# A change to a kernel

A Trainium2 kernel in Tile. Each change is traced through the code before it is run; then its result is given, and at the end why.

## The inputs

From the reference program:

~~~python
D_MODEL = 2048
BATCH = 1
SEQ = 512
DEPTH = 2
D_MIX = D_MODEL
CONV_W = D_MIX // 4
CONV_K = 3
SB_HEADS = 8
SB_HD = 128
SB_W = SB_HEADS * SB_HD
SB_BLOCK = 128
GLA_HEADS = 4
GLA_W = D_MIX - CONV_W - SB_W
GLA_DV = GLA_W // GLA_HEADS
GLA_DK = GLA_DV // 2
GLA_LR = 16
GLA_TAU = 16.0
GLA_CHUNK = 64
EPS = 1e-6
IN_SPLITS = (CONV_W,) * 4 + (SB_W,) * 4 + (GLA_HEADS * GLA_DK,) * 2 + (GLA_W,) * 2 + (GLA_LR,)
N_IN = sum(IN_SPLITS)
kernel_name = "hybrid_conv_stickbreak_gla_parallel"
_drawn_inputs = setup_inputs
def setup_inputs(seed: int = 0) -> dict:
    key = jax.random.key(seed)
    ks = jax.random.split(key, 12)
    f32 = jnp.float32
    n = lambda k, shape: jax.random.normal(k, shape, f32)
    x = n(ks[0], (BATCH, SEQ, D_MODEL))
    norm_g = 1.0 + 0.02 * n(ks[1], (DEPTH, D_MODEL))
    w_in = n(ks[2], (DEPTH, D_MODEL, N_IN)) * D_MODEL ** -0.5
    conv_w = n(ks[3], (DEPTH, CONV_K, CONV_W)) * CONV_K ** -0.5
    conv_b = 0.02 * n(ks[4], (DEPTH, CONV_W))
    sb_qn_g = 1.0 + 0.02 * n(ks[5], (DEPTH, SB_HD))
    sb_kn_g = 1.0 + 0.02 * n(ks[6], (DEPTH, SB_HD))
    gla_w_up = n(ks[7], (DEPTH, GLA_LR, GLA_HEADS * GLA_DK)) * GLA_LR ** -0.5
    gla_b_up = 0.02 * n(ks[8], (DEPTH, GLA_HEADS * GLA_DK))
    gla_on_g = 1.0 + 0.02 * n(ks[9], (DEPTH, GLA_DV))
    w_out = n(ks[10], (DEPTH, D_MIX, D_MODEL)) * (D_MIX ** -0.5) * 0.5
    return {"x": x, "norm_g": norm_g, "w_in": w_in, "conv_w": conv_w, "conv_b": conv_b,
            "sb_qn_g": sb_qn_g, "sb_kn_g": sb_kn_g, "gla_w_up": gla_w_up, "gla_b_up": gla_b_up,
            "gla_on_g": gla_on_g, "w_out": w_out}
def setup_inputs(seed=0):
    import zlib
    import numpy as np
    out = dict(_drawn_inputs(seed))
    spreads = {}
    factors = {'norm_g': 4.135,
     'conv_b': 26.472,
     'sb_qn_g': 35.278,
     'sb_kn_g': 35.661,
     'gla_b_up': 63.602,
     'gla_on_g': 64.0}
    for name, (base, spread) in spreads.items():
        noise = np.random.default_rng([zlib.crc32(name.encode()), seed]).standard_normal(out[name].shape)
        drawn = base * np.exp(spread * noise) if base else spread * noise
        out[name] = __import__('jax').numpy.asarray(drawn.astype(out[name].dtype))
    for name, factor in factors.items():
        out[name] = (out[name] * factor).astype(out[name].dtype)
    return out
~~~

## The kernel

This version passes the check below. Parts that the changes do not touch are left out, as marked.

~~~python
import concourse.bass as bass
import concourse.tile as tile
from concourse import bass_isa, mybir
from concourse._compat import with_exitstack
F32 = mybir.dt.float32
F16 = mybir.dt.float16
BF16 = mybir.dt.bfloat16
I32 = mybir.dt.int32
U8 = mybir.dt.uint8
AF = mybir.ActivationFunctionType
ALU = mybir.AluOpType
AX = mybir.AxisListType
LNEXP = "natural_log_exp_and_others"
PSUM = bass.MemoryType.PSUM
DRAM = bass.MemoryType.DRAM
P = 128
EPS = 1e-6
TAU = 16.0
XBITS = 8.0
RED = bass_isa.ReduceOp
CV_H, CV_B, CV_C, CV_G = 0, 512, 1024, 1536
SB_Q, SB_K, SB_V, SB_G = 2048, 3072, 4096, 5120
GL_Q, GL_K, GL_V, GL_G, GL_LR = 6144, 6400, 6656, 7168, 7680
QUICK = ((3, 4, 6), (3, 4, 5, 6))
CHUNKS = ((((3, 0), (2, 512)), (3, 2)), (((0, 0), (1, 128)), (0, 1)))
@with_exitstack
def hybrid_trunk(ctx, tc, x, norm_g, w_in, conv_w, conv_b, sb_qn_g, sb_kn_g,
                 gla_w_up, gla_b_up, gla_on_g, w_out, out):
    nc = tc.nc
    V, S, G, T = nc.vector, nc.scalar, nc.gpsimd, nc.tensor
    depth, D = norm_g.shape
    seq = x.shape[1]
    KT = D // P
    NT = seq // P
    HK = KT // 2
    GW = 256
    LR = 16
    GX = GW + LR
    NG = D // GW
    const = ctx.enter_context(tc.tile_pool(name="const", bufs=1))
    stage = ctx.enter_context(tc.tile_pool(name="stage", bufs=2))
    wpool = ctx.enter_context(tc.tile_pool(name="wpool", bufs=3))
    big = ctx.enter_context(tc.tile_pool(name="big", bufs=4))
    work = ctx.enter_context(tc.tile_pool(name="work", bufs=2))
    small = ctx.enter_context(tc.tile_pool(name="small", bufs=2))
    psp = ctx.enter_context(tc.tile_pool(name="psp", bufs=3, space=PSUM))
    psz = ctx.enter_context(tc.tile_pool(name="psz", bufs=2, space=PSUM))
    psm = ctx.enter_context(tc.tile_pool(name="psm", bufs=1, space=PSUM))
    dram = ctx.enter_context(tc.tile_pool(name="dram", bufs=1, space=DRAM))
    uid = [0]
    def nm(s):
        uid[0] += 1
        return f"{s}_{uid[0]}"
    def sm(n, tag, bufs=None):
        return small.tile([P, n], F32, tag=tag, name=nm(tag), bufs=bufs)
    def wk(shape, tag, bufs=None, dt=F32):
        return work.tile(shape, dt, tag=tag, name=nm(tag), bufs=bufs)
    def newbig(tag, shape, dt):
        return big.tile(shape, dt, tag="big", name=nm(tag))
    def bank(pool, tag):
        return pool.tile([P, 512], F32, tag=tag, name=nm("ps" + tag))
    def bank2():
        return psz.tile([P, 2, 512], F32, tag="z", name=nm("psz"))
    S.preload_act_table_set(LNEXP)
    xin = x.rearrange("b s d -> (b s) d")
    xs = dram.tile([seq, D], F32, tag="xs", name="xs")
    xt = [newbig("x", [P, 2, D], F32) for _ in range(2)]
    def xload(t):
        nc.sync.dma_start(xt[t // 2][:, t % 2, :], xin[t * P:(t + 1) * P, :])
    grow = wk([4, D // 4], "e")
    nc.sync.dma_start(grow, norm_g[0].rearrange("(r c) -> r c", r=4))
    ngr = const.tile([P, depth, KT], F32, tag="ngr", name="ngr")
    S.dma_start(ngr, norm_g.rearrange("l (p k) -> p l k", k=KT))
    xload(0)
    order = tc.manual_schedule(engines={mybir.EngineType.DVE, mybir.EngineType.Activation})
    order.__enter__()
    ones = const.tile([P, 1], F32, tag="ones", name="ones")
    V.memset(ones, 1.0)
    epst = const.tile([P, 1], F32, tag="epst", name="epst")
# ... lines 80 to 88 left out
    ident = const.tile([P, P], F32, tag="ident", name="ident")
    V.tensor_scalar(ident, colno, pno, None, ALU.is_equal)
    LEV = [64, 32, 16, 8, 4, 2, 1, 0]
    masks = const.tile([P, len(LEV), P], U8, tag="masks", name="masks")
    def make_masks():
        bits = wk([P, 2, P], "e", dt=I32)
        V.tensor_copy(bits[:, 0, :], colno)
        V.tensor_copy(bits[:, 1, :], pno.to_broadcast([P, P]))
        V.tensor_tensor(bits[:, 0, :], bits[:, 0, :], bits[:, 1, :], ALU.bitwise_xor)
        far = bits[:, 1, :].bitcast(F32)
        V.tensor_copy(far, bits[:, 0, :])
        V.tensor_scalar(bits[:, 1, :], bits[:, 1, :], 0x7F800000, None, ALU.bitwise_and)
        for li, h in enumerate(LEV):
            V.tensor_scalar(masks[:, li, :], far, float(h), None, ALU.is_equal)
    avg = const.tile([P, 1], F32, tag="avg", name="avg")
    G.memset(avg, 1.0 / P)
    HT = P // 2
    def gains(l):
        gb = [wk([P, D // 2], "g") for _ in range(2)]
        for h in range(2):
            S.dma_start(gb[h], norm_g[l, h * (D // 2):(h + 1) * (D // 2)].partition_broadcast(P))
        return gb
    NP = depth * (12 + 4 + 1 + 1 + 2 + 1)
# ... lines 112 to 126 left out
    par = const.tile([P, NP], F32, tag="par", name="par")
    def pcol(k, i):
        return par[:, base[k] + i:base[k] + i + 1]
    def allmax(src, n, tag):
        gm = sm(n, tag + "gm")
        G.partition_all_reduce(gm, src, P, RED.absmax)
        return gm
    def pow2(dst, m, lift, tag):
        c = sm(dst.shape[-1], tag + "pc")
        V.tensor_scalar(c, m, 2.0 ** -90, None, ALU.max)
        V.tensor_scalar(c.bitcast(I32), c.bitcast(I32), 0x7F800000, None, ALU.bitwise_and)
        V.tensor_scalar(dst, c, 2.0 ** lift, None, ALU.mult)
    def rsqrt(dst, src, scale, n, tag):
        r0 = sm(n, tag + "r0")
        S.activation(r0, src, AF.Ln, scale=scale, bias=epst)
        S.activation(r0, r0, AF.Exp, scale=-0.5)
        m = sm(n, tag + "rm")
        V.tensor_scalar(m, src, scale, EPS, ALU.mult, ALU.add)
        t = sm(n, tag + "rt")
        V.scalar_tensor_tensor(t, r0, -0.5, r0, ALU.mult, ALU.mult)
        V.tensor_tensor(t, t, m, ALU.mult)
        V.scalar_tensor_tensor(dst, t, 1.5, r0, ALU.add, ALU.mult)
    identb = const.tile([P, P], BF16, tag="identb", name="identb")
# ... lines 150 to 152 left out
    def gain_bits(i):
        S.activation(g3[:, i, :], grow, AF.Copy)
        if i < 2:
            V.tensor_tensor(grow, grow, g3[:, i, :], ALU.subtract)
    gps_ = [bank2(), bank2()]
    def spread(h):
        for a in range(2):
            r = 2 * h + a
            for i in range(3):
                T.matmul(gps_[h][:, a, :], identb[:4, r:r + 1].to_broadcast([4, P]), g3[:, i, :], start=i == 0,
                         stop=i == 2)
    def gain_copy(h):
        gb.append(wk([P, D // 2], "g"))
        S.activation(gb[h], gps_[h].rearrange("p a c -> p (a c)"), AF.Copy)
    xun = const.tile([P, depth], F32, tag="xun", name="xun")
    kg = const.tile([P, depth, P], F32, tag="kg", name="kg")
    zun = const.tile([P, depth], F32, tag="zun", name="zun")
    nzun = const.tile([P, depth], F32, tag="nzun", name="nzun")
    nbu = const.tile([P, depth, 2], F32, tag="nbu", name="nbu")
    onmax = const.tile([P, depth], F32, tag="onmax", name="onmax")
    gmx = sm(depth, "gmx")
    gain_bits(0)
    V.tensor_reduce(gmx, ngr, AX.X, ALU.max, apply_absolute_value=True)
# ... lines 176 to 186 left out
    xsc = const.tile([P, depth], F32, tag="xsc", name="xsc")
# ... lines 188 to 190 left out
    cmask = const.tile([P, P], BF16, tag="cmask", name="cmask")
    V.tensor_scalar(cmask, colno, pno, -1e30, ALU.is_ge, ALU.mult)
    after = const.tile([P, P], BF16, tag="after", name="after")
# ... lines 194 to 199 left out
            V.tensor_reduce(onmax[:, l:l + 1], pcol("on", l), AX.X, ALU.max, apply_absolute_value=True)
# ... lines 201 to 225 left out
        for gi in range(NG):
# ... lines 227 to 232 left out
    def load(i):
        with tc.high_priority():
            load_(i)
    staged, whole, peak, scales = {}, {}, {}, {}
    def junk(n):
        return wk([P, HK * GX], "junk", 1, dt=U8)[:, :n]
    def fetch(i):
        l, src, cols = specs[i]
        staged[i] = st = []
        whole[i] = stage.tile([P, KT, GX], F32, tag="st", name=nm("st"))
# ... lines 243 to 251 left out
    def wmax(i, h):
        n = sum(c[1] for c in specs[i][2])
        if h == 0:
            peak[i] = sm(2, "wm")
        S.activation(junk(HK * n).rearrange("p (k n) -> p k n", k=HK), staged[i][h][:, :, :n], AF.Square,
                     accum_out=peak[i][:, h:h + 1])
    def wscale(i):
# ... lines 259 to 276 left out
        u = sm(1, "wu", bufs=6)
        V.tensor_tensor(u, p2, mixun[l] if src is w_out else xun[:, l:l + 1], ALU.mult)
        loaded[i] = ([], u)
        scales[i] = sc
    def wpeak0(part):
        if part == 0:
            peak[0] = sm(3, "wm0")
        if part < 2:
            ks = slice(0, HK) if part == 0 else slice(HK // 2, HK)
            n = (ks.stop - ks.start) * GW
            S.activation(junk(n).rearrange("p (k n) -> p k n", n=GW), staged[0][part][:, ks, :GW], AF.Square,
                         accum_out=peak[0][:, part:part + 1])
        else:
            V.tensor_reduce(peak[0][:, 2:3], staged[0][1][:, :HK // 2, :GW], AX.XY, ALU.max,
                            apply_absolute_value=True)
    def whi0(h, q, eng):
        if q == 0:
            wh = wpool.tile([P, HK, GX], F16, tag="wh", name=nm("wh"))
            wl = wpool.tile([P, HK, GX], F16, tag="wl", name=nm("wl"))
            loaded[0][0].append((wh, wl))
        wh = loaded[0][0][h][0]
        ks = slice(q * (HK // 2), (q + 1) * (HK // 2))
        if eng is S:
            S.activation(wh[:, ks, :GW], staged[0][h][:, ks, :GW], AF.Copy, scale=scales[0])
        else:
            V.tensor_scalar(wh[:, ks, :GW], staged[0][h][:, ks, :GW], scales[0], None, ALU.mult)
    lasthi = {}
    def whi(i, h):
        n = sum(c[1] for c in specs[i][2])
        wh = wpool.tile([P, HK, GX], F16, tag="wh", name=nm("wh"))
        wl = wpool.tile([P, HK, GX], F16, tag="wl", name=nm("wl"))
        lasthi[i] = S.activation(wh[:, :, :n], staged[i][h][:, :, :n], AF.Copy, scale=scales[i])
        loaded[i][0].append((wh, wl))
    def wlo(i, h):
        n = sum(c[1] for c in specs[i][2])
        wh, wl = loaded[i][0][h]
        V.scalar_tensor_tensor(wl[:, :, :n], staged[i][h][:, :, :n], scales[i], wh[:, :, :n], ALU.mult, ALU.subtract)
    def load_(i):
        with tc.issue_after(lasthi[i - 1].ins):
            for h in range(2):
                wmax(i, h)
        wscale(i)
        if i in quick:
            wsums(i)
            return
        for h in range(2):
            whi(i, h)
            wlo(i, h)
    def wsums(i):
        sc = scales[i]
        b11, b12, b21, b22 = (whole[i][:, r::2, c * P:(c + 1) * P] for r in range(2) for c in range(2))
        room = []
        def split(b):
            if not room:
                if len(loaded[i][0]) < 6:
                    a = [wpool.tile([P, HK, GX], F16, tag=t, name=nm(t)).rearrange("p k c -> p (k c)")
                         for t in ("wh", "wl")]
                    room.extend([p_[:, n * HK * P:(n + 1) * HK * P] for p_ in a] for n in range(2))
                else:
                    room.append([wk([P, HK * P], t, dt=F16) for t in ("e", "ga")])
            h_, l_ = (a.rearrange("p (k c) -> p k c", c=P) for a in room.pop(0))
            hi = S.activation(h_, b, AF.Copy, scale=sc)
            V.scalar_tensor_tensor(l_, b, sc, h_, ALU.mult, ALU.subtract)
            loaded[i][0].append((h_, l_))
            return hi
        split(b11)
        split(b22)
        V.tensor_tensor(b22, b12, b22, ALU.add)
        V.tensor_tensor(b12, b11, b12, ALU.add)
        V.tensor_tensor(b11, b11, b22, ALU.add)
        split(b11)
        lasthi[i] = split(b22)
        split(b21)
        split(b12)
        V.tensor_tensor(b21, b11, b21, ALU.add)
        split(b21)
    def weights():
        i = cursor[0]
        cursor[0] += 1
        if i + 2 < len(specs):
            with tc.high_priority():
                fetch(i + 2)
        if i and i + 1 < len(specs):
            load(i + 1)
        return loaded.pop(i)
    fetch(0)
    for t in range(1, NT):
        xload(t)
    fetch(1)
    for dst, ap in rows:
        nc.sync.dma_start(dst, ap)
    ssq = sm(NT * NG, "ssq").rearrange("p (t g) -> p t g", g=NG)
    xscale = {}
    def xnorm(l, t):
        tot = ssq[:, t, 0:1]
        if l:
            tot = sm(1, "xtot")
            V.tensor_reduce(tot, ssq[:, t, :], AX.X, ALU.add)
        rstd = sm(1, "xrstd")
        rsqrt(rstd, tot, 1.0 / D, 1, "x")
        rs_ = sm(1, "xrs")
        V.tensor_tensor(rs_, rstd, xsc[:, l:l + 1], ALU.mult)
        xscale[t] = rs_
    def xgain(t, h):
        xv = xt[t // 2][:, t % 2, h * (D // 2):(h + 1) * (D // 2)]
        V.scalar_tensor_tensor(xv, xv, xscale[t], gb[h], ALU.mult, ALU.mult)
    xps = {}
    def xhigh(t, h, dst):
        xv = xt[t // 2][:, t % 2, :]
        xps[t, h] = ps = bank2().rearrange("p a (k c) -> p (a k) c", c=P)
        for i in range(HK):
            k = h * HK + i
            T.matmul(ps[:, i, :], xv[:, k * P:(k + 1) * P], ident, start=i % 4 == 0, stop=True, is_transpose=True,
                     skip_group_check=True)
        S.activation(dst[0][:, t, h * HK:(h + 1) * HK, :], ps, AF.Copy)
    def xlow(t, h, dst, on_pe):
        ps = xps.pop((t, h))
        xh, xl = (a[:, t, h * HK:(h + 1) * HK, :] for a in dst)
        if not on_pe:
            V.tensor_tensor(xl, ps, xh, ALU.subtract)
            return
        for i in range(0, HK, 4):
            T.matmul(ps[:, i:i + 4, :], negi, xh[:, i:i + 4, :], start=False, stop=True, skip_group_check=True)
        S.activation(xl, ps, AF.Copy)
    def xprep(l, t, dst):
        xnorm(l, t)
        for h in range(2):
            xgain(t, h)
            if t >= NT // 2:
                xhigh(t, h, dst)
                xlow(t, h, dst, False)
                continue
            xv = xt[t // 2][:, t % 2, h * (D // 2):(h + 1) * (D // 2)]
            parts = wk([P, 2, D // 2], *((("raw", 1), ("qp", 1))[h] if t else ("th", 2)), F16)
            S.activation(parts[:, 0], xv, AF.Copy)
            V.tensor_tensor(parts[:, 1], xv, parts[:, 0], ALU.subtract)
            for i in range(2):
                nc.sync.dma_start_transpose(dst[i][:, t, h * HK:(h + 1) * HK, :], parts[:, i])
    def halves(tag):
        return [newbig(tag, [P, NT, KT, P], F16) for _ in range(2)]
    mix = halves("x")
    def xsquare(t):
        S.activation(junk(D), xt[t // 2][:, t % 2, :], AF.Square, accum_out=ssq[:, t, 0:1])
# ... lines 420 to 445 left out
    xsquare(2)
    xlow(1, 0, mix, False)
    xlow(1, 1, mix, False)
    xnorm(0, 2)
    xgain(2, 0)
# ... lines 451 to 457 left out
    xgain(3, 1)
    xlow(2, 0, mix, False)
    xlow(2, 1, mix, False)
    wmax(1, 1)
    wscale(1)
    xhigh(3, 0, mix)
    xhigh(3, 1, mix)
    whi(1, 0)
    xlow(3, 0, mix, False)
    xlow(3, 1, mix, False)
    wlo(1, 0)
    whi(1, 1)
    wlo(1, 1)
    make_masks()
    order.__exit__(None, None, None)
    for l in range(depth):
        last = l == depth - 1
        xh, xl = mix
        def project_cols():
            w, u = weights()
            ps = [bank(psp, "p") for _ in range(2)]
            for h in range(2):
                wh, wl = w[h]
                for c, o in enumerate(ps):
                    cs = slice(c * P, (c + 1) * P)
                    for kk in range(HK):
                        k = h * HK + kk
                        st_ = (h == 0 and kk == 0)
                        en = (h == 1 and kk == HK - 1)
                        T.matmul(o, wh[:, kk, cs], xh[:, :, k, :], start=st_, stop=False)
                        T.matmul(o, wh[:, kk, cs], xl[:, :, k, :], start=False, stop=False)
                        T.matmul(o, wl[:, kk, cs], xh[:, :, k, :], start=False, stop=en)
            return ps, u
        def tok_mm(o, ah, al, w, t, k, n, st_, en):
            wh, wl = w[k // HK]
            kk = k % HK
            T.matmul(o, ah[:, t, k, :], wh[:, kk, :n], start=st_, stop=False, skip_group_check=True)
            T.matmul(o, ah[:, t, k, :], wl[:, kk, :n], start=False, stop=False, skip_group_check=True)
            T.matmul(o, al[:, t, k, :], wh[:, kk, :n], start=False, stop=en, skip_group_check=True)
        def project_toks(ah, al, late=()):
            w, u = weights()
            ps = [bank(psp, "p") for _ in range(2)]
            rounds = [[k for k in range(h * HK, (h + 1) * HK) if k not in late] for h in range(2)] + [list(late)]
            lastk = [q for q in rounds if q][-1][-1]
            for ks in rounds:
                for t in range(NT):
                    o = ps[t // 2][:, (t % 2) * GW:(t % 2 + 1) * GW]
                    for k in ks:
                        tok_mm(o, ah, al, w, t, k, GW, k == 0 and t % 2 == 0, k == lastk)
            return ps, u
        def msums():
            parts = [[wk([P, 2, HK, P], tag, bufs, F16) for _ in range(2)] for tag, bufs in
                     (("zw", None), ("v", None), ("th", 2))]
            parts.append([wk([P, 2, HK, P], tag, 1, F16) for tag in ("raw", "qp")])
            if last:
                room = [newbig("x", [P, 4, HK, P], F32)[:, n] for _ in range(2) for n in range(3)]
            for t in range(2):
                (h11, h12), (h21, h22), (l11, l12), (l21, l22) = (
                    (a[:, q, 0::2, :], a[:, q, 1::2, :]) for a in mix for q in (t, t + 2))
                def put(n, a):
                    hi, lo = (p_[:, t] for p_ in parts[n])
                    S.activation(hi, a, AF.Copy)
                    V.tensor_tensor(lo, a, hi, ALU.subtract)
                if last:
                    e, g, f = room[3 * t:3 * t + 3]
                else:
                    e, g, f = (wk([P, HK, P], tag) for tag in ("g", "g", "kT"))
                V.tensor_tensor(e, h21, h22, ALU.subtract)
                V.tensor_tensor(f, l21, l22, ALU.subtract)
                V.tensor_tensor(e, e, f, ALU.add)
                V.tensor_tensor(g, h11, e, ALU.subtract)
                V.tensor_tensor(g, g, l11, ALU.add)
                put(0, g)
                put(1, e)
                V.tensor_tensor(e, h12, g, ALU.subtract)
                V.tensor_tensor(e, e, l12, ALU.add)
                put(2, e)
                V.tensor_tensor(g, g, h22, ALU.subtract)
                V.tensor_tensor(g, g, l22, ALU.subtract)
                put(3, g)
            return parts
        def project_quick(sums):
            (w11, w22, wT2, wT3, w21, wt1, wT4), u = weights()
            (pa, pd), (pb, pf) = ([bk[:, n * GW:(n + 1) * GW] for n in range(2)]
                                  for bk in [bank(psp, "p") for _ in range(2)])
            a11, a12, a22 = ([a[:, 2 * r:2 * r + 2, c::2, :] for a in mix] for r, c in ((0, 0), (0, 1), (1, 1)))
            s_, a21_22, a12_s, a11_21 = sums
            def prod(o, w, a, start, stop=False):
                for t in range(2):
                    for kk in range(HK):
                        for i, (p_, q_) in enumerate(((0, 0), (0, 1), (1, 0))):
                            T.matmul(o[:, t * P:(t + 1) * P], a[p_][:, t, kk, :], w[q_][:, kk, :],
                                     start=start and t == kk == i == 0, stop=stop and kk == HK - 1 and i == 2,
                                     skip_group_check=True)
            def half(a, r, c):
                return y[:, 2 * r:2 * r + 2, c * P:(c + 1) * P], a.rearrange("p (t c) -> p t c", c=P)
            y = wk([P, NT, GW], "g")
            tmp = wk([P, 4, GW], "g")
            p1, v_, d7, u_ = (tmp[:, n, :] for n in range(4))
            prod(pa, w11, a11, True)
            S.activation(p1, pa, AF.Copy)
            prod(pf, w22, a12_s, True)
            prod(pb, wT2, s_, False)
            V.tensor_tensor(v_, pb, p1, ALU.subtract)
            prod(pd, wT3, a11_21, False)
            S.activation(d7, pd, AF.Copy)
            prod(pa, w21, a12, False)
            o, a = half(pa, 0, 0)
            S.activation(o, a, AF.Copy)
            prod(pb, wt1, a21_22, False, True)
            V.tensor_tensor(u_, pb, p1, ALU.subtract)
            o, a = half(pf, 0, 1)
            V.tensor_tensor(o, a, half(u_, 0, 1)[1], ALU.add)
            o, a = half(u_, 1, 1)
            V.tensor_tensor(o, a, half(d7, 1, 1)[1], ALU.subtract)
            yield 0, y[:, :2, :].rearrange("p a c -> p (a c)"), u
            prod(pd, wT4, a22, False, True)
            o, a = half(pd, 1, 0)
            V.tensor_tensor(o, a, half(v_, 1, 0)[1], ALU.subtract)
            yield 2, y[:, 2:, :].rearrange("p a c -> p (a c)"), u
        def project_by_token(ah, al, n):
            w, u = weights()
            ps = []
            for t in range(NT):
                o = bank(psp, "p")
                for i, (a_, part) in enumerate(((ah, 0), (al, 0), (ah, 1))):
                    for k in range(KT):
                        T.matmul(o[:, :n], a_[:, t, k, :], w[k // HK][part][:, k % HK, :n],
                                 start=i == 0 and k == 0, stop=i == 2 and k == KT - 1)
                ps.append(o)
                yield t, o, u
        def gate(ps, u, mx=None):
            g = wk([P, 2, seq], "g")
            for c in range(2):
                y = g[:, c, :]
                S.activation(y, ps[c], AF.Copy, scale=u)
                a = wk([P, seq], "ga")
                S.activation(a, y, AF.Abs)
                S.activation(a, a, AF.Exp, scale=-1.0)
                S.activation(a, a, AF.Ln, bias=1.0)
                V.scalar_tensor_tensor(a, y, 0.0, a, ALU.min, ALU.subtract)
                S.activation(a, a, AF.Exp)
                V.tensor_tensor(y, y, a, ALU.mult)
            if mx is not None:
                V.tensor_reduce(mx, g, AX.XY, ALU.max, apply_absolute_value=True)
            return g
        mix = halves("m")
        mh, ml = mix
        spare = [[mh[:, t, 4:12, :].rearrange("p k c -> p (k c)")[:, n * seq:(n + 1) * seq] for n in range(2)]
                 for t in range(NT)]
        src16, tgt16 = spare[:2], [[a.rearrange("p (t h c) -> p t h c", t=NT, h=2) for a in b] for b in spare[2:]]
        att16 = [ml[:, t, 4:12, :].rearrange("p k c -> p (k c)").rearrange("p (t h c) -> p t h c", t=NT, h=2)
                 for t in range(2)]
        for a in mh, ml:
            G.memset(a[:, :, 4:12, :], 0.0)
        pmix = sm(8, "pmix")
        split, common = set(), []
        def mixscale(j, m, tag, top=11.0):
            pow2(pmix[:, j:j + 1], m, -top, tag)
            s_ = sm(1, tag + "smix")
            V.reciprocal(s_, pmix[:, j:j + 1])
            return s_
        def mixsplit(k, y, s_, t0=0):
            y3 = y.rearrange("p (t c) -> p t c", c=P)
            ts_ = slice(t0, t0 + y3.shape[1])
            s_ = common[0] if common else s_
            split.add(k)
            S.activation(mh[:, ts_, k, :], y3, AF.Copy, scale=s_)
            V.scalar_tensor_tensor(ml[:, ts_, k, :], y3, s_, mh[:, ts_, k, :], ALU.mult, ALU.subtract)
        gv = [wk([P, 2, NT, GW], "v", dt=F16) for _ in range(2)]
        gu = sm(2, "gu")
        def split_v(v, t, o):
            S.activation(v[:, 0, t, :], o, AF.Copy, scale=2.0 ** -14)
            V.scalar_tensor_tensor(v[:, 1, t, :], o, 2.0 ** -14, v[:, 0, t, :], ALU.mult, ALU.subtract)
        for t, o, u in project_by_token(xh, xl, GW):
# ... lines 633 to 692 left out
        for p in range(2):
# ... lines 694 to 698 left out
            gsc.append(mixscale(6 + p, m, "g"))
        def split_src(e, dst, b):
            hi, lo = (dst(a) for a in src16[b])
            S.activation(hi, e, AF.Copy)
            V.tensor_tensor(lo, e, hi, ALU.subtract)
        def split_tgt(e, b):
            for hh in range(2):
                hs = slice(hh * HT, (hh + 1) * HT)
                eh = e[hs].rearrange("p (g c) -> p g c", c=HT)
                hi, lo = (a[hs, :, hh, :] for a in tgt16[b])
                S.activation(hi, eh, AF.Copy)
                V.tensor_tensor(lo, eh, hi, ALU.subtract)
        def mm3(o, sb, ss, tb, g0, g1):
            for i, (a, b) in enumerate(((0, 0), (0, 1), (1, 0))):
                T.matmul(o, src16[sb][a][:, ss], tgt16[tb][b][:, g0:g1].rearrange("p g h c -> p (g h c)"),
                         start=i == 0, stop=i == 2)
        tsl = [slice(t * P, (t + 1) * P) for t in range(NT)]
        for p in range(2):
# ... lines 717 to 722 left out
                def sides(a):
                    a4 = a.rearrange("p (b s j) -> p b s j", s=2, j=h)
                    return a4[:, :, 0, :], a4[:, :, 1, :]
# ... lines 726 to 759 left out
            for two, bias in ((0, (nT[:, p, 0:1], None, nT[:, p, 2:3], None)),
# ... lines 761 to 763 left out
                for t in range(NT):
                    tgt = int(t >= 2 if two else t % 2)
                    et = e[:, tgt, n[tgt] * P:(n[tgt] + 1) * P]
                    n[tgt] += 1
                    S.activation(et, Pp[:, tsl[t]], AF.Exp, scale=(-1.0 if tgt else 1.0) / TAU,
                                 bias=bias[t] if bias[t] is not None else 0.0)
                    V.scalar_tensor_tensor(et, et, 1.0, (q_ if tgt else k_)[:, tsl[t]], ALU.min, ALU.mult)
                split_src(e[:, 0, :], lambda a: a[:, :256], two)
                split_tgt(e[:, 1, :], two)
            for i in range(NT):
                S.activation(att16[0][:, i], attd[:, i], AF.Copy, scale=2.0 ** -21)
                V.scalar_tensor_tensor(att16[1][:, i], attd[:, i], 2.0 ** -21, att16[0][:, i], ALU.mult, ALU.subtract)
            ax = [wk([P, 2, 512], tag, dt=F16) for tag in ("za", "za", "e")]
# ... lines 777 to 782 left out
            for a, o in zip(ax, (aps[:, 0], aps[:, 1], aps2[:, 0])):
                S.activation(a[:, 0], o, AF.Copy, scale=2.0 ** -21)
                V.scalar_tensor_tensor(a[:, 1], o, 2.0 ** -21, a[:, 0], ALU.mult, ALU.subtract)
            ops2 = bank2()
            for hh in range(2):
                ops_ = ops2[:, hh, :]
                seqmm = [(tsl[t], t, [a[:, t, hh, :] for a in att16]) for t in range(NT)]
                for t, cs, a, g0, g1 in ((0, tsl[1], ax[0], 0, 2), (2, tsl[3], ax[0], 2, 4),
                                         (0, slice(256, 512), ax[1], 0, 4), (1, slice(256, 512), ax[2], 0, 4)):
                    seqmm.append((cs, t, [a[:, i].rearrange("p (g h c) -> p g h c", h=2, c=HT)[:, g0:g1, hh, :]
                                          for i in range(2)]))
                for i, (cs, t, a) in enumerate(seqmm):
                    for n, (vi, ai) in enumerate(((0, 0), (0, 1), (1, 0))):
                        T.matmul(ops_[:, cs], gv[p][:, vi, t, hh * P:(hh + 1) * P], a[ai], start=i == n == 0,
                                 stop=i == len(seqmm) - 1 and n == 2, skip_group_check=True)
            for hh in range(2):
                ops_ = ops2[:, hh, :]
# ... lines 800 to 803 left out
                ms = bank(psm, "m")
                T.matmul(ms, avg.to_broadcast([P, P]), sq, start=True, stop=True)
                r_ = wk([P, seq], "e")
                S.activation(r_, ms, AF.Ln, bias=epst)
                S.activation(r_, r_, AF.Exp, scale=-0.5)
                V.tensor_tensor(sq, r_, r_, ALU.mult)
                V.scalar_tensor_tensor(sq, ms, EPS, sq, ALU.add, ALU.mult)
                V.tensor_scalar(sq, sq, -0.5, 1.5, ALU.mult, ALU.add)
                V.tensor_tensor(r_, r_, sq, ALU.mult)
                V.tensor_tensor(o_, o_, r_, ALU.mult)
                V.scalar_tensor_tensor(o_, o_, pcol("on", l), gg[p][:, hh, :], ALU.mult, ALU.mult)
                mixsplit(12 + 2 * p + hh, o_, gsc[p])
        def weight_ratio():
            pmx = allmax(pmix, 8, "r")
            V.tensor_reduce(pmx[:, 0:1], pmx, AX.X, ALU.max)
            mixun[l] = pmx[:, 0:1]
            rp = sm(1, "rpm")
            V.reciprocal(rp, mixun[l])
            rt_ = sm(8, "ratio")
            V.tensor_scalar(rt_, pmix, rp, None, ALU.mult)
            for j in [j for j in range(8) if 2 * j in split]:
                ks = slice(2 * j, 2 * j + 1 + (2 * j + 1 in split))
                for m in mh, ml:
                    V.tensor_scalar(m[:, :, ks, :], m[:, :, ks, :], rt_[:, j:j + 1], None, ALU.mult)
            common.append(rp)
        def conv_in(j, then=lambda: None):
            ps, u = project_cols()
            hb = wk([P, 2, seq], "qT")
            for c in range(2):
                S.activation(hb[:, c, :], ps[c], AF.Copy, scale=u)
            then()
            ps, u = project_cols()
            uc = wk([P, 2, seq], "raw", 1) if j else wk([P, 2, seq], "zw")
            for c in range(2):
                V.scalar_tensor_tensor(uc[:, c, :], ps[c], u, hb[:, c, :], ALU.mult, ALU.mult)
            y = wk([P, 2, seq], "kT")
            for c in range(2):
                ch = 2 * j + c
                def w_(i):
                    return pcol("cw", (l * 3 + i) * 4 + ch)
                V.tensor_scalar(y[:, c, :], uc[:, c, :], w_(2), pcol("cb", l * 4 + ch), ALU.mult, ALU.add)
                for d in (1, 2):
                    V.scalar_tensor_tensor(y[:, c, d:], uc[:, c, :seq - d], w_(2 - d), y[:, c, d:], ALU.mult, ALU.add)
            then()
            return y
        def conv_out(j, y, then=lambda: None):
# ... lines 850 to 853 left out
            def limit(m):
                V.tensor_reduce(m, y, AX.XY, ALU.max, apply_absolute_value=True)
                return m
            then()
            if j:
                V.tensor_scalar(bound[:, 1:2], limit(bound[:, 0:1]), loaded[cursor[0]][1], 2.0 ** 29, ALU.mult, ALU.mult)
                s_ = mixscale(j, bound[:, 1:2], "c", 12.0)
                weight_ratio()
            ps, u = project_cols()
            for c in range(2):
                V.scalar_tensor_tensor(y[:, c, :], ps[c], u, y[:, c, :], ALU.mult, ALU.mult)
            if not j:
                s_ = mixscale(j, limit(bound[:, 0:1]), "c")
            for c in range(2):
                mixsplit(2 * j + c, y[:, c, :], s_)
        conv_out(0, conv_in(0))
        later = []
        def go():
            if later:
                later.pop(0)()
        def attend(j, qT, kT, vh, vl, vu, g, s_):
            th = [None, None]
            def scores(hh):
                th[hh] = wk([P, 2, 10, P], "th", 2, F16)
                for n, (qtiles, _) in enumerate(CHUNKS):
                    zw = sum((t + 1) * P for t, _ in qtiles)
                    z = bank2().rearrange("p a c -> p (a c)")
                    for t, o in qtiles:
                        for i, (a_, b_) in enumerate(((0, 0), (0, 1), (1, 0))):
                            T.matmul(z[:, o:o + (t + 1) * P], qT[:, a_, t, hh, :], kT[:, b_, :t + 1, hh, :],
                                     start=i == 0 and o % 512 == 0, stop=i == 2, skip_group_check=True)
                    a = wk([P, 896], "za")
                    parts = a.bitcast(F16)
                    a = a[:, :zw]
                    zs = zun[:, l:l + 1]
                    S.activation(a, z[:, :zw], AF.Abs, scale=zs)
                    S.activation(a, a, AF.Exp, scale=-1.0)
                    S.activation(a, a, AF.Ln, bias=1.0)
                    w = wk([P, zw], "zw")
                    S.activation(w, z[:, :zw], AF.Relu, scale=nzun[:, l:l + 1])
                    V.scalar_tensor_tensor(w, w, -1.0, a, ALU.mult, ALU.subtract)
                    V.scalar_tensor_tensor(a, z[:, :zw], zs, w, ALU.mult, ALU.subtract)
# ... lines 896 to 910 left out
            def values(hh):
# ... lines 912 to 927 left out
                for n, (_, cols) in enumerate(CHUNKS):
                    q0 = min(cols)
                    a = op[:, 2 * n:2 * n + 2, :]
                    V.scalar_tensor_tensor(y[:, q0:q0 + 2, :], a[:, ::-1, :] if cols[0] > cols[1] else a, vu[:, 1:2],
                                           g[:, hh, q0 * P:(q0 + 2) * P].rearrange("p (t c) -> p t c", c=P),
                                           ALU.mult, ALU.mult)
                mixsplit(4 + 2 * j + hh, y.rearrange("p t c -> p (t c)"), s_)
            later.extend((lambda: scores(0), lambda: scores(1), lambda: values(0), lambda: values(1)))
        for j in range(4):
            bm = sm(2, "bm")
            ps, u = project_toks(xh, xl)
            vhl = wk([P, 2, NT, GW], "v", dt=F16)
            vh, vl = vhl[:, 0], vhl[:, 1]
            for b in range(2):
                bs = slice(2 * b, 2 * b + 2)
                v3 = ps[b].rearrange("p (a c) -> p a c", a=2)
                S.activation(vh[:, bs, :], v3, AF.Copy, scale=2.0 ** -14)
                V.scalar_tensor_tensor(vl[:, bs, :], v3, 2.0 ** -14, vh[:, bs, :], ALU.mult, ALU.subtract)
            V.tensor_reduce(bm[:, 0:1], vh, AX.XY, ALU.max, apply_absolute_value=True)
            vu = sm(2, "vu")
            V.tensor_scalar(vu[:, 0:1], u, 2.0 ** 14, None, ALU.mult)
# ... lines 949 to 954 left out
            V.scalar_tensor_tensor(m, gm, vu[:, 0:1], bm[:, 1:2], ALU.mult, ALU.mult)
            s_ = mixscale(2 + j, m, "b")
            go()
            qkT = []
            for gain in (None, kg[:, l, :]):
                ps, u = project_toks(xh, xl)
                sq = sm(8, "qs")
                raw = wk([P, NT, GW], "raw", 1)
                for b in range(2):
                    rb = raw[:, 2 * b:2 * b + 2, :]
                    S.activation(rb, ps[b].rearrange("p (a c) -> p a c", a=2), AF.Copy)
                    e = wk([P, 2 * GW], "e")
                    S.activation(e, rb.rearrange("p a c -> p (a c)"), AF.Square)
# ... lines 968 to 973 left out
                if gain is None:
                    r8 = raw.rearrange("p a (h c) -> p (a h) c", c=P)
                    V.tensor_tensor(r8, r8, rs.rearrange("p (a o) -> p a o", o=1).to_broadcast([P, 8, P]), ALU.mult)
                else:
                    for t in range(NT):
                        for hh in range(2):
                            rp = raw[:, t, hh * P:(hh + 1) * P]
                            V.scalar_tensor_tensor(rp, rp, rs[:, 2 * t + hh:2 * t + hh + 1], gain, ALU.mult, ALU.mult)
                top = 2.0 ** 10 if gain is None else 1.0
                parts = wk([P, 2, NT * GW], "qp", 1, F16)
                S.activation(parts[:, 0], raw.rearrange("p t c -> p (t c)"), AF.Copy, scale=top)
                V.scalar_tensor_tensor(parts[:, 1], raw.rearrange("p t c -> p (t c)"), top, parts[:, 0],
                                       ALU.mult, ALU.subtract)
                nT_ = wk([P, 2, NT, 2, P], "kT" if qkT else "qT", dt=F16)
                for i in range(2):
                    nc.sync.dma_start_transpose(nT_[:, i].rearrange("p t h c -> p (t h) c"), parts[:, i])
                qkT.append(nT_)
                go()
            attend(j, *qkT, vh, vl, vu, g, s_)
        conv_out(1, conv_in(1, go), go)
        while later:
            go()
        if not last:
            xt = [newbig("x", [P, 2, D], F32) for _ in range(2)]
            ssq = sm(NT * NG, "ssq").rearrange("p (t g) -> p t g", g=NG)
        res_src = xin if l == 0 else xs
        def finish(gi, t, n, ps, u, rt, ot):
            cs = slice(gi * GW, (gi + 1) * GW)
            dst = ot[:, t:t + n, :] if last else xt[t // 2][:, t % 2:t % 2 + n, cs]
            V.scalar_tensor_tensor(dst, ps.rearrange("p (a c) -> p a c", c=GW)[:, :n, :], u, rt[:, t:t + n, :],
                                   ALU.mult, ALU.add)
            to = out[0] if last else xs
            nc.sync.dma_start(to[t * P:(t + n) * P, cs].rearrange("(t p) c -> p t c", p=P), dst)
            if not last:
                for i in range(n):
                    S.activation(junk(GW), dst[:, i, :], AF.Square, accum_out=ssq[:, t + i, gi:gi + 1])
        for gi in range(NG):
            rt = wk([P, NT, GW], "qT")
            S.dma_start(rt, res_src[:, gi * GW:(gi + 1) * GW].rearrange("(t p) c -> p t c", p=P))
            ot = wk([P, NT, GW], "kT") if last else None
            if gi == 1:
                sums = msums()
            if gi in QUICK[l]:
                for t, o, u in project_quick(sums):
                    finish(gi, t, 2, o, u, rt, ot)
                if gi == max(QUICK[l]) and not last:
                    gb = gains(l + 1)
            elif gi == NG - 1:
                for t, o, u in project_by_token(mh, ml, GW):
                    finish(gi, t, 1, o[:, :GW], u, rt, ot)
                    if not last:
                        with tc.high_priority():
                            xprep(l + 1, t, mix)
            else:
                ps, u = project_toks(mh, ml, (11, 2, 3) if gi < 2 else ())
                for b in range(2):
                    finish(gi, 2 * b, 2, ps[b], u, rt, ot)
_INS = ["x", "norm_g", "w_in", "conv_w", "conv_b", "sb_qn_g", "sb_kn_g",
        "gla_w_up", "gla_b_up", "gla_on_g", "w_out"]
_OUTS = [((1, 512, 2048), "float32")]
def kernel(**inputs):
    import numpy as _np
    import concourse.bacc as _bacc
    import concourse.tile as _tile
    from concourse import mybir as _mybir
    from concourse.bass_utils import run_bass_kernel_spmd as _run
    nc = _bacc.Bacc("TRN2", target_bir_lowering=False, num_devices=1)
    arrays, args = {}, []
    for name in _INS:
        a = _np.ascontiguousarray(inputs[name])
        arrays[f"in_{name}_dram"] = a
        args.append(nc.dram_tensor(f"in_{name}_dram", a.shape, _mybir.dt.from_np(a.dtype), kind="ExternalInput").ap())
    for i, (shape, dtype) in enumerate(_OUTS):
        dt = _mybir.dt.from_np(_np.dtype(dtype))
        args.append(nc.dram_tensor(f"out_{i}_dram", shape, dt, kind="ExternalOutput").ap())
    with _tile.TileContext(nc, schedule_with_timeline_sim=True) as tc:
        hybrid_trunk(tc, *args)
    r = _run(nc, [arrays], core_ids=[0])
    got = tuple(r.results[0][f"out_{i}_dram"] for i in range(len(_OUTS)))
    return got[0]
~~~

## The check

Each version is built for the chip and then run in the instruction-level simulator with its race detector on. The run must end, and the outputs must be finite and agree with the reference within bounds. A version can fail by a data race, a semaphore race, a deadlock, NaN or inf, wrong values, a read of memory that it has not written, or a refusal by the build. The simulator fills memory that was never written with NaN and refuses most reads of bytes that still belong to an earlier tile. Tile gives a tile its slot at its first write; tiles of one tag take their slots in the order in which the code first writes them, while other ready work may be reordered; a deadlock over slots is found when the kernel is built. The race detector takes semaphore waits and drains, with what follows from them, as order. Queue order serves between TensorE's matmuls and transposes, except in the row-tile case below; on another engine it does not order a compute instruction's write after an earlier compute instruction's read, whatever the distance. It also counts as data races, when nothing orders them, two engines on one PSUM bank and 32-partition quadrant, reads included; two matmuls from different row tiles of one tiling mode into one bank and quadrant; and two Pool instructions in which different Q7 cores both read or both write the same 16 partitions, the cores being counted from each operand's start partition. A wait on an engine's compute instruction covers its earlier compute instructions. Most reads of SBUF or PSUM bytes last written under another tensor's name are refused, padding included.

## Change 1, to the kernel above

~~~diff
--- before.py
+++ after.py
@@ -22,6 +22,7 @@
 SB_Q, SB_K, SB_V, SB_G = 2048, 3072, 4096, 5120
 GL_Q, GL_K, GL_V, GL_G, GL_LR = 6144, 6400, 6656, 7168, 7680
 QUICK = ((3, 4, 6), (3, 4, 5, 6))
+AHEAD = (8, 17, 21)
 CHUNKS = ((((3, 0), (2, 512)), (3, 2)), (((0, 0), (1, 128)), (0, 1)))
 @with_exitstack
 def hybrid_trunk(ctx, tc, x, norm_g, w_in, conv_w, conv_b, sb_qn_g, sb_kn_g,
@@ -340,16 +341,16 @@
             loaded[i][0].append((h_, l_))
             return hi
         split(b11)
+        V.tensor_tensor(b11, b11, b12, ALU.add)
+        V.tensor_tensor(b12, b12, b22, ALU.add)
+        split(b12)
+        V.tensor_tensor(b12, b11, b22, ALU.add)
+        split(b12)
+        lasthi[i] = split(b22)
+        V.tensor_tensor(b22, b12, b21, ALU.add)
+        split(b21)
+        split(b11)
         split(b22)
-        V.tensor_tensor(b22, b12, b22, ALU.add)
-        V.tensor_tensor(b12, b11, b12, ALU.add)
-        V.tensor_tensor(b11, b11, b22, ALU.add)
-        split(b11)
-        lasthi[i] = split(b22)
-        split(b21)
-        split(b12)
-        V.tensor_tensor(b21, b11, b21, ALU.add)
-        split(b21)
     def weights():
         i = cursor[0]
         cursor[0] += 1
@@ -509,6 +510,8 @@
             parts = [[wk([P, 2, HK, P], tag, bufs, F16) for _ in range(2)] for tag, bufs in
                      (("zw", None), ("v", None), ("th", 2))]
             parts.append([wk([P, 2, HK, P], tag, 1, F16) for tag in ("raw", "qp")])
+            def do(f, *a):
+                steps.append(f(*a))
             if last:
                 room = [newbig("x", [P, 4, HK, P], F32)[:, n] for _ in range(2) for n in range(3)]
             for t in range(2):
@@ -517,27 +520,26 @@
                 def put(n, a):
                     hi, lo = (p_[:, t] for p_ in parts[n])
                     S.activation(hi, a, AF.Copy)
-                    V.tensor_tensor(lo, a, hi, ALU.subtract)
+                    do(V.tensor_tensor, lo, a, hi, ALU.subtract)
                 if last:
                     e, g, f = room[3 * t:3 * t + 3]
                 else:
                     e, g, f = (wk([P, HK, P], tag) for tag in ("g", "g", "kT"))
-                V.tensor_tensor(e, h21, h22, ALU.subtract)
-                V.tensor_tensor(f, l21, l22, ALU.subtract)
-                V.tensor_tensor(e, e, f, ALU.add)
-                V.tensor_tensor(g, h11, e, ALU.subtract)
-                V.tensor_tensor(g, g, l11, ALU.add)
+                do(V.tensor_tensor, f, h22, l22, ALU.add)
+                do(V.tensor_tensor, e, h21, f, ALU.subtract)
+                do(V.tensor_tensor, e, e, l21, ALU.add)
+                do(V.tensor_tensor, g, h11, e, ALU.subtract)
+                do(V.tensor_tensor, g, g, l11, ALU.add)
                 put(0, g)
+                do(V.tensor_tensor, f, g, f, ALU.subtract)
+                put(3, f)
                 put(1, e)
-                V.tensor_tensor(e, h12, g, ALU.subtract)
-                V.tensor_tensor(e, e, l12, ALU.add)
+                do(V.tensor_tensor, e, h12, g, ALU.subtract)
+                do(V.tensor_tensor, e, e, l12, ALU.add)
                 put(2, e)
-                V.tensor_tensor(g, g, h22, ALU.subtract)
-                V.tensor_tensor(g, g, l22, ALU.subtract)
-                put(3, g)
             return parts
         def project_quick(sums):
-            (w11, w22, wT2, wT3, w21, wt1, wT4), u = weights()
+            (w11, wT3, wT2, w22, w21, wt1, wT4), u = weights()
             (pa, pd), (pb, pf) = ([bk[:, n * GW:(n + 1) * GW] for n in range(2)]
                                   for bk in [bank(psp, "p") for _ in range(2)])
             a11, a12, a22 = ([a[:, 2 * r:2 * r + 2, c::2, :] for a in mix] for r, c in ((0, 0), (0, 1), (1, 1)))
@@ -556,11 +558,11 @@
             p1, v_, d7, u_ = (tmp[:, n, :] for n in range(4))
             prod(pa, w11, a11, True)
             S.activation(p1, pa, AF.Copy)
-            prod(pf, w22, a12_s, True)
-            prod(pb, wT2, s_, False)
-            V.tensor_tensor(v_, pb, p1, ALU.subtract)
             prod(pd, wT3, a11_21, False)
             S.activation(d7, pd, AF.Copy)
+            prod(pb, wT2, s_, True)
+            V.tensor_tensor(v_, pb, p1, ALU.subtract)
+            prod(pf, w22, a12_s, False)
             prod(pa, w21, a12, False)
             o, a = half(pa, 0, 0)
             S.activation(o, a, AF.Copy)
@@ -823,8 +825,8 @@
             V.tensor_scalar(rt_, pmix, rp, None, ALU.mult)
             for j in [j for j in range(8) if 2 * j in split]:
                 ks = slice(2 * j, 2 * j + 1 + (2 * j + 1 in split))
-                for m in mh, ml:
-                    V.tensor_scalar(m[:, :, ks, :], m[:, :, ks, :], rt_[:, j:j + 1], None, ALU.mult)
+                S.activation(mh[:, :, ks, :], mh[:, :, ks, :], AF.Copy, scale=rt_[:, j:j + 1])
+                V.tensor_scalar(ml[:, :, ks, :], ml[:, :, ks, :], rt_[:, j:j + 1], None, ALU.mult)
             common.append(rp)
         def conv_in(j, then=lambda: None):
             ps, u = project_cols()
@@ -997,11 +999,16 @@
             xt = [newbig("x", [P, 2, D], F32) for _ in range(2)]
             ssq = sm(NT * NG, "ssq").rearrange("p (t g) -> p t g", g=NG)
         res_src = xin if l == 0 else xs
+        steps, out_ = [], {}
+        def order(a, b):
+            tc.add_manual_dep(a.ins, b.ins.name, mybir.DependencyInfo(
+                mybir.DependencyClass.NoSync, mybir.DependencyReason.DATA), reason="order")
         def finish(gi, t, n, ps, u, rt, ot):
             cs = slice(gi * GW, (gi + 1) * GW)
             dst = ot[:, t:t + n, :] if last else xt[t // 2][:, t % 2:t % 2 + n, cs]
-            V.scalar_tensor_tensor(dst, ps.rearrange("p (a c) -> p a c", c=GW)[:, :n, :], u, rt[:, t:t + n, :],
-                                   ALU.mult, ALU.add)
+            out_.setdefault(gi, []).append(
+                V.scalar_tensor_tensor(dst, ps.rearrange("p (a c) -> p a c", c=GW)[:, :n, :], u, rt[:, t:t + n, :],
+                                       ALU.mult, ALU.add))
             to = out[0] if last else xs
             nc.sync.dma_start(to[t * P:(t + n) * P, cs].rearrange("(t p) c -> p t c", p=P), dst)
             if not last:
@@ -1013,6 +1020,12 @@
             ot = wk([P, NT, GW], "kT") if last else None
             if gi == 1:
                 sums = msums()
+                for a in steps[AHEAD[0]:]:
+                    order(a, out_[0][1])
+            if gi == 2:
+                for n in range(2):
+                    for a in steps[AHEAD[1 + n]:]:
+                        order(a, out_[1][n])
             if gi in QUICK[l]:
                 for t, o, u in project_quick(sums):
                     finish(gi, t, 2, o, u, rt, ot)
@@ -1025,7 +1038,7 @@
                         with tc.high_priority():
                             xprep(l + 1, t, mix)
             else:
-                ps, u = project_toks(mh, ml, (11, 2, 3) if gi < 2 else ())
+                ps, u = project_toks(mh, ml, (11, 2, 3) if not gi else ())
                 for b in range(2):
                     finish(gi, 2 * b, 2, ps[b], u, rt, ot)
 _INS = ["x", "norm_g", "w_in", "conv_w", "conv_b", "sb_qn_g", "sb_kn_g",
~~~

### Trace

**Step 1. Hunks in order.**
- a. Constant `AHEAD = (8, 17, 21)`.
- b. `wsums`: new order of adds and splits on quarters `b11..b22` of `whole[i]`; slots from `wh`/`wl`, the seventh from `e`/`ga`.
- c. `msums`: helper `do` records VectorE instructions in `steps`.
- d. `msums` body: new arithmetic on `e, g, f` (tags `g`, `g`, `kT`, or `room` in `big`), puts in order 0, 3, 1, 2.
- e. `project_quick`: unpack order of the seven weights.
- f. `project_quick`: product order and `start` flags on banks (pa, pd) and (pb, pf).
- g. `weight_ratio`: `mh` rescale moves to ScalarE.
- h. `steps`, `out_`, `order`; `finish` records its VectorE instruction.
- i. Manual edges at gi 1 and 2.
- j. `late` only for gi 0.

**Step 2. Weight algebra (b, e).** Is each split the same matrix as before?
Old: w11=B11, w22=B22, wT2=B11+B12+B22, wT3=B12+B22, w21=B21, wt1=B11+B12, wT4=B11+B12+B22+B21.
New, in trace order:
- split B11; then b11=B11+B12, b12=B12+B22.
- split(b12) is wT3.
- b12=b11+b22=B11+B12+B22, split as wT2.
- split(b22)=B22, not yet overwritten.
- b22=b12+b21, the full sum.
- split(b21)=B21, split(b11)=B11+B12, split(b22)=wT4.

This matches `(w11, wT3, wT2, w22, w21, wt1, wT4)`. The number of splits stays seven, so `room` fills the same way: three `wh`/`wl` pairs, then `e`/`ga`. First use follows slot order: w11, wT3, wT2, w22, w21, wt1, wT4.

**Step 3. Activation algebra (d).** f=A22; e=A21−A22; g=A11−e. put 0 is g; put 3 is g−A22; put 1 is e; put 2 is A12−g. All four agree with the old values up to fp32 rounding of the added fp16 halves. In `f = h22 + l22` both inputs are fp16 SBUF starting at partition 0, with an fp32 output. `f` is written before its read.

**Step 4. PSUM flags (f).** The Trainium skill, "PSUM — Partial Sum Buffer", states that a start clears the written-bits of the whole bank, and that a matmul without start overwrites where the bit is clear.
- Bank A: `prod(pa, w11, a11, True)` clears it. pd then overwrites its own columns 256–511, and `prod(pa, w21, a12, False)` adds onto bits still set.
- Bank B: `prod(pb, wT2, s_, True)` is now the first write and carries the start. `prod(pf, w22, a12_s, False)` overwrites clear columns, and `wt1` adds to pb.

One start per bank, on the first write in each. The mid-group reads `p1`, `d7`, `v_` lie in one bank tile with the writes, and Tile orders same-bank pairs within a tile.

**Step 5. Rescale on ScalarE (g).** A Copy with a `[P,1]` pointer scale into fp16 `mh` has the form `mixsplit` already uses with `s_`; here it is in place. The access has three free dims, `[4, 1 or 2, 128]`. The ratio is a quotient of powers of two. Groups 12–15 come from GLA `mixsplit` before `weight_ratio`; `split` limits the loop to written groups.

**Step 6. Counting `steps`.** Per t: indices 0–4 (f, e, e, g, g), 5 (lo of put 0), 6 (f), 7 (lo 3), 8 (lo 1), 9, 10 (e), 11 (lo 2). That is 12 per t and 24 in all. AHEAD 8, 17, 21 fall at lo 1 of t=0, lo 0 of t=1, and the first `e` rewrite of t=1. `out_[0]` and `out_[1]` each hold two entries (b=0, 1; gi 0 and 1 go through `project_toks`), so the indices exist.

**Step 7. Direction of the edge.** `order(a, b)` passes `a.ins, b.ins.name`. In every call `a` is a step and `b` a finish. At gi 1, `a` is traced after `out_[0][1]`; at gi 2, `a` is traced before `out_[1][n]`. The signature names the first argument `from_inst`. That allows two readings: the steps follow the finish, or the finish follows the steps. Both are traced.

**Step 8. Reading one: steps wait on finishes.** Steps 8–23 wait on finish(0, b=1); 17–23 wait on `out_[1][0]`; 21–23 wait on `out_[1][1]`. Does finish(1) need anything that steps 17–23 release?
- Its inputs are `rt` (tag `qT`, allocated before `msums`), the banks of gi 1, `u`, and the weights of gi 1, loaded during `weights()` of gi 0.
- Banks: tag `p` has 3 slots; gi 1's second bank needs finish(0, b=0) only.
- Layer 0, `kT`: `ot` is None, f takes one slot per t, and 2 slots suffice. `g` for t=1 waits on t=0's readers, up to step 11 and the ScalarE copies, which need only finish(0).
- Layer 0, `big`: `mh`, `ml` and two `xt`; the old `xh`, `xl` are released after the last `project_cols`.
- Layer 1: `ot` uses `kT`, ot(1) in the second slot. `room` takes two `big` slots next to `mh`, `ml`.
- `parts` slots `raw`, `qp` are now first written in put 3 of t=0, after their earlier uses in the layer.

Is there a first-write order in a shared tag running from steps 17–23 to finish(1)? All `parts` tiles are first written at t=0. Load(gi 2) is not quick. Load(gi 3), with its `e`/`ga` tiles, is traced in gi 2. `y` and `tmp` in tag `g` belong to gi 3, after the steps. No cycle forms.

**Step 9. Reading two: finishes wait on steps.** finish(0, b=1) would wait on steps 8–23. Do these need it?
- Layer 0: they read `mh`, `ml` and tags `g`, `kT`, `zw`, `v`, `th`, `raw`, `qp`, none of which finish(0) holds (`qT`, `p`, `xt`).
- Layer 1, tag `big`: `room` needs the old `xh`/`xl` slots, released earlier. `ot(0)` in `kT` is unrelated to `room`.
- The gi 2 edges agree with trace order.

This reading is also acyclic.

**Step 10. Does reordering break data order?** The edges join VectorE instructions with no shared bytes: steps touch `e, g, f, parts`, finishes touch `xt`/`ot`. The data dependencies were recorded at trace time and keep their semaphores. The ScalarE `hi` copies wait on steps. `whi` of gi 1, a ScalarE instruction that finish(1) needs, is traced before `msums` and under `high_priority`. Placement on the queue follows readiness.

**Step 11. Name `order`.** The def inside the layer loop rebinds `order` in the same function. `order.__exit__(None, None, None)` runs before the loop, so the context object is no longer needed. `steps` is bound before `msums` is called at gi 1.

**Step 12. `late` (j).** For gi 1, `rounds` is [0–7], [8–15], []. `lastk` is 15, and the start stays at `k == 0 and t % 2 == 0`. The same path already serves the attention projections and gi 2. `fetch`, `wscale` and `conv_out` are partly left out and are not relied on.

**Step 13. Weighing.** The algebra, the bank flags and the first writes all close. The riskiest new access is `prod(pf, w22, a12_s, False)`, closed by `prod(pb, wT2, s_, True)` ahead of it in TensorE order. The remaining risk is the backward manual edges, which are acyclic under both readings but could still meet a build-time slot cycle through the omitted lines. The forecast is a pass.

Verdict before the run: it passes the check (chance of passing: 80 in 100).

### Result

The version deadlocked.

~~~text
DeadlockException: Deadlock detected!
Tile x_1919_17453 (needed by I-17461, InstTensorTensor from kernel.py::514) is waiting for a slot of tag 'big' of pool 'big' (bufs=4); all of that tag's slots are held by m_1099_10112, m_1100_10113, x_1918_17452, x_1920_17454.
Tile wh_1971_17983 (needed by I-17985, InstActivation from kernel.py::339) is waiting for a slot of tag 'wh' of pool 'wpool' (bufs=3); all of that tag's slots are held by wh_1950_17737, wh_1952_17746, wh_1954_17753.
Tile qT_2006_18761 (needed by I-18762, InstDMACopy from kernel.py::1019) is waiting for a slot of tag 'qT' of pool 'work' (bufs=2); all of that tag's slots are held by qT_1960_17961, qT_1983_18361.
Tile st_1985_18364 (needed by I-18365, InstDMACopy from kernel.py::248) is waiting for a slot of tag 'st' of pool 'stage' (bufs=2); all of that tag's slots are held by st_1941_17718, st_1962_17964.
If the tiles on a line above must be live at the same time, raise bufs= for their tag or give some of them another tag.
  line 1062, in kernel: with _tile.TileContext(nc, schedule_with_timeline_sim=True) as tc:
~~~

## Trying a fix

In the last layer `room` calls `newbig` inside both loops, so it makes six whole tiles and not two. From the ids, `x_1918`, `x_1919` and `x_1920` are `e`, `g` and `f` of t=0, and I-17461 is the fourth step, `g = h11 - e`. `m_1099` and `m_1100` are `mh` and `ml`; with `e` and `f` they fill the four slots. The old code spent `f` in `e + f` before `g` was written; the change keeps `f` until `g - f`, so `g` never gets a slot. The `wh`, `qT` and `st` lines stall behind the quick products, which need the sums. A repair must fit three live scratches per t into two slots. Allocating each tile once and slicing it by `n` does so; more `bufs` would cost space for nothing.

~~~diff
--- before.py
+++ after.py
@@ -514,5 +514,5 @@
                 steps.append(f(*a))
             if last:
-                room = [newbig("x", [P, 4, HK, P], F32)[:, n] for _ in range(2) for n in range(3)]
+                room = [a[:, n] for a in [newbig("x", [P, 4, HK, P], F32) for _ in range(2)] for n in range(3)]
             for t in range(2):
                 (h11, h12), (h21, h22), (l11, l12), (l21, l22) = (
~~~

Two `room` tiles join `mh` and `ml`, exactly four `big` slots, and each holds `e`, `g` and `f` of one t in separate slices. No slot request then depends on a scratch still in use. The tile size is unchanged, so space stays the same. The waiting `qT` tiles suggest that the finishes of gi 0 to 2 had completed, so the manual edges should not close a cycle. A fault in the later numerics or a race could still be hidden. Chance of passing: 88 in 100.

The patched version passed the check.

The run confirms the count: with two `room` tiles the check passes, edges included; nothing was run on a chip. The patch cures the fault and gives up no part of the change. "A repair must fit three live scratches per t into two slots" is too strong, and "for nothing" is false: a fifth `big` slot would also satisfy the live count, for 16 KiB more per partition, if that fits.

## Why change 1 failed

The deciding rule is in the message: tiles that are live together must fit the `bufs` of their tag. A slice of a tile holds the whole tile's slot.

The passing kernel has the same `room` line. It was protected because `f` was last read in `V.tensor_tensor(e, e, f, ALU.add)`, before the first write of `g`, so only two of the three scratch tiles were live at once. That matched the two slots left beside `mh` and `ml`.

On a chip. The build stops while the instructions are being ordered, so no program exists and nothing reaches a chip.

The trace in hindsight. Step 8 went wrong with "`room` takes two `big` slots next to `mh`, `ml`". It counted one tile per `_`. Step 9 considered when the old `xh`/`xl` slots come free, but not how many `room` asks for. "No cycle forms", "This reading is also acyclic" and, in step 13, the claim that the first writes close and the forecast therefore fall with it.

Step 3 checked the new arithmetic for values, operand placement and write before read, not for tile lifetimes. It did not note that `do(V.tensor_tensor, f, g, f, ALU.subtract)` extends the life of `f` past the first write of `g`.

Step 13 put the remaining risk on the manual edges and the omitted lines. The patched version keeps those edges unchanged and passes, so they are not the fault, which lies in printed lines. The counts of step 6 (12 per `t`, 24 in all) hold on recount.

To carry over. When a change reorders arithmetic so that a temporary is read later than before, count how many times the allocating call actually runs, even on an unchanged line. Then count the tiles of that tag live at each first write against `bufs`, separately for each branch such as `if last`.
